# A change to a kernel

A Trainium2 kernel in Tile. Each change is traced through the code before it is run; then its result is given, and at the end why.

## The inputs

From the reference program:

~~~python
D_MODEL = 1024
BATCH = 1
SEQ = 256
DEPTH = 4
GRID_W = 64
CTX_LEN = 256
N_MIXERS = 4
N_GM = (DEPTH + 3) // 4
N_AT = (DEPTH + 2) // 4
N_HY = (DEPTH + 1) // 4
N_SSD = DEPTH // 4
NORM_EPS = 1e-6
FFN_HIDDEN = -(-8 * D_MODEL // (3 * 256)) * 256
GM_CHUNK = 128
GM_WIDTH = 2 * D_MODEL
GM_GROUPS = 8
AT_HEAD_DIM = 64
AT_Q_HEADS = D_MODEL // AT_HEAD_DIM
AT_KV_HEADS = 4
AT_Q_BLOCK = 128
ROPE_THETA = 10000.0
HY_ORDER = 2
HY_SHORT = 3
HY_BANDS = 16
HY_EMB = 1 + 2 * HY_BANDS
HY_FILT_W = 64
HY_FILT_OUT = 2 * (HY_ORDER - 1) * D_MODEL
HY_TARGET = 1e-2
HY_FAST_PCT = 0.3
HY_SLOW_PCT = 1.5
HY_MAX_DECAY = math.log(HY_TARGET) / HY_FAST_PCT
HY_MIN_DECAY = math.log(HY_TARGET) / HY_SLOW_PCT
SSD_INNER = 2 * D_MODEL
SSD_HEAD_DIM = 64
SSD_HEADS = SSD_INNER // SSD_HEAD_DIM
SSD_GROUPS = 4
SSD_STATE = 128
SSD_CONV = 3
SSD_CHUNK = 128
SSD_CONV_DIM = SSD_INNER + 2 * SSD_GROUPS * SSD_STATE
SSD_PROJ = SSD_INNER + SSD_CONV_DIM + 2 * SSD_HEADS
F32 = jnp.float32
~~~

The reference program's inputs, by name, type and shape:

~~~text
x: float32 [1, 256, 1024]
c: float32 [1, 1024]
ctx: float32 [1, 256, 1024]
c_ctx: float32 [1024]
norm1_g: float32 [4, 1024]
norm2_g: float32 [4, 1024]
mod_w: float32 [4, 1024, 6144]
mod_b: float32 [4, 6144]
ffn_w_in: float32 [4, 1024, 5632]
ffn_w_out: float32 [4, 2816, 1024]
final_g: float32 [1024]
gm_w_in: float32 [1, 1024, 4096]
gm_ln_g: float32 [1, 2048]
gm_ln_b: float32 [1, 2048]
gm_ws: float32 [1, 8, 128, 128]
gm_bs: float32 [1, 8, 128]
gm_w_out: float32 [1, 2048, 1024]
at_w_qkv: float32 [1, 1024, 1536]
at_q_g: float32 [1, 64]
at_k_g: float32 [1, 64]
at_w_out: float32 [1, 1024, 1024]
hy_w_in: float32 [1, 1024, 3072]
hy_conv_w: float32 [1, 3, 3072]
hy_conv_b: float32 [1, 3072]
hy_filt_w1: float32 [1, 33, 64]
hy_filt_b1: float32 [1, 64]
hy_filt_w2: float32 [1, 64, 64]
hy_filt_b2: float32 [1, 64]
hy_filt_w3: float32 [1, 64, 2048]
hy_filt_freq: float32 [1, 64]
hy_skip: float32 [1, 1024]
hy_w_out: float32 [1, 1024, 1024]
ssd_w_in: float32 [1, 1024, 5184]
ssd_conv_w: float32 [1, 3, 3072]
ssd_conv_b: float32 [1, 3072]
ssd_a_log: float32 [1, 2, 32]
ssd_dt_bias: float32 [1, 2, 32]
ssd_d_skip: float32 [1, 32]
ssd_norm_g: float32 [1, 2048]
ssd_w_out: float32 [1, 2048, 1024]
~~~

## The kernel

This version passes the check below. Parts that the changes do not touch are left out, as marked.

~~~python
import math
import numpy as np
import concourse.bass as bass
import concourse.tile as tile
from concourse import mybir
F32 = mybir.dt.float32
BF16 = mybir.dt.bfloat16
F32R = mybir.dt.float32r
I32 = mybir.dt.int32
AF = mybir.ActivationFunctionType
ALU = mybir.AluOpType
AX = mybir.AxisListType
P = 128
D = 1024
KT = D // P
SEQ = 256
CTX = 256
T = SEQ + CTX
DEPTH = 4
EPS = 1e-6
FFN = 2816
FT = FFN // P
GW = 2048
HEADS, KVH, HD = 16, 4, 64
SI = 2048
SG, SN, SH = 4, 128, 32
AHEAD = 100
LAG = 3
class Trunk:
    def __init__(self, tc, I, stack):
        self.tc, self.nc, self.I = tc, tc.nc, I
        nc = self.nc
        E = stack.enter_context
        self.cp = E(tc.tile_pool(name="consts", bufs=1))
        self.xp = E(tc.tile_pool(name="xres", bufs=1))
        self.wp = E(tc.tile_pool(name="wring", bufs=3))
        self.mp_guard = tc.tile_pool(name="modw", bufs=3, side="right")
        self.mp = self.mp_guard.__enter__()
        self.hp = E(tc.tile_pool(name="hmod", bufs=1))
        self.tp = E(tc.tile_pool(name="tmp", bufs=2))
        self.dp = E(tc.tile_pool(name="dram", bufs=1, space=bass.MemoryType.DRAM))
        self.spec = self.dp.tile([2, P, 2, 2, 512], F32, name="spec")
        self.pm = E(tc.tile_pool(name="pmm", bufs=8, space=bass.MemoryType.PSUM))
        self.modT, self.G = {}, {}
        self.soon, self.R, self.H, self.rest = [], None, None, None
        self.fill(iter(()), 0.0)
    def tmp(self, cols=T, dt=F32, tag="t", bufs=4):
        return self.tp.tile([P, cols], dt, tag=tag, bufs=bufs, name=tag)
    def psum(self):
        return self.pm.tile([P, 512], F32, tag="mm", name="mm")
    def load(self, name, shape, pool=None, tag=None):
        t = (pool or self.cp).tile(list(shape), F32, tag=tag or name, name=name)
        (self.nc.gpsimd if pool else self.nc.sync).dma_start(t, self.I[name])
        return t
    def setup(self):
        nc = self.nc
        cs = self.load("cT", [P, KT, 2])
        self.ident = self.load("ident", [P, P])
        self.ones = self.cp.tile([P, P], F32, tag="ones", name="ones")
        nc.vector.memset(self.ones, 1.0)
        self.cst = self.cp.tile([P, KT, 32], F32, tag="cst", name="cst")
        nc.vector.memset(self.cst, 0.0)
        nc.scalar.activation(self.cst[:, :, 0:2], cs, AF.Silu)
    def setup_x(self):
        self.x = []
        for k in range(KT):
            t = self.xp.tile([P, T], F32, tag=f"x{k}", name=f"x{k}")
            self.nc.sync.dma_start(t, self.I["xT"][k])
            self.x.append(t)
        self.modb = self.load("modb", [P, DEPTH, 48, 2])
        self.ng = self.load("ng", [P, DEPTH, 2, KT, 2])
        self.fg = self.load("fg", [P, KT])
    def setup_c(self):
        nc = self.nc
        self.cbc = self.mp.tile([P, 2, D], F32, tag="cbc", name="cbc", bufs=1)
        for v in range(2):
            for h in range(2):
                ps = self.psum()
                for j in range(4):
                    nc.tensor.matmul(ps[:, j * P:(j + 1) * P],
                                     self.cst[:, 4 * h + j, v:v + 1].to_broadcast([P, P]), self.ident,
                                     start=True, stop=True)
                nc.scalar.copy(self.cbc[:, v, h * 512:(h + 1) * 512], ps)
    def mod_tiles(self, i):
        if i not in self.modT:
            self.modT[i] = self.cp.tile([P, 48, 2], F32, tag="modT", name="modT", bufs=2)
            self.G[i] = self.cp.tile([P, 2, KT, 2], F32, tag="modG", name="modG", bufs=2)
        return self.modT[i], self.G[i]
    def mod_gain(self, i, n):
        m, g = self.mod_tiles(i)
        v = 32 if n else 8
        self.nc.vector.scalar_tensor_tensor(g[:, n], m[:, v:v + 8, :], 1.0, self.ng[:, i, n], ALU.add, ALU.mult)
    def mod_weights(self, pool):
        self.wm = {}
        for kt in range(KT):
            for h in range(2):
                src = self.I["modw0"][kt, h]
                if kt < 4:
                    w = pool.tile([P, 1024], F32, tag="wm0", name="wm0", bufs=8)
                    self.nc.sync.dma_start(w, src)
                    w = [w[:, :512], w[:, 512:]]
                else:
                    w = [self.hp.tile([P, 512], F32, tag=f"h{e}{2 * (kt - 4) + h}", name="wm0") for e in "hl"]
                    for j in range(2):
                        self.nc.sync.dma_start(w[j], src[:, j * 512:(j + 1) * 512])
                self.wm[kt, h] = w
                yield
    def mod_first(self):
        nc = self.nc
        m, g = self.mod_tiles(0)
        ps = self.psum()
        for kt in range(KT):
            for h in range(2):
                for jj in range(2):
                    j = 2 * h + jj
                    nc.tensor.matmul(ps[32 * j:32 * j + 32, :], self.cst[:, kt, :], self.wm[kt, h][jj],
                                     start=(kt == 0), stop=(kt == KT - 1))
                yield
        s = self.tmp(tag="sq", bufs=3)
        nc.scalar.copy(s, ps)
        pt = self.psum()
# ... lines 122 to 125 left out
            pt.rearrange("p (b j v) -> p j b v", b=4, j=4)[:, :, :, 0:2],
            self.modb[:, 0, 0:16, :].rearrange("p (j b) v -> p j b v", j=4), ALU.add)
        self.mod_gain(0, 0)
    def start(self, pool):
        self.setup()
        self.setup_c()
        filters, weights, first = self.filters(pool), self.mod_weights(pool), self.mod_first()
        run = lambda gen, n: [next(gen, None) for _ in range(n)]
        run(filters, 1)
        run(weights, 2)
        run(filters, 2)
        run(weights, 3)
        self.setup_x()
        run(weights, 11)
        run(first, 5)
        for n in range(5, 16):
            run(first, 1)
            if n == 15:
                r = self.rstd_rows(self.x, T, D, pool=False)
            if n > 7:
                run(filters, 1)
        with self.tc.high_priority(AHEAD):
            run(first, 1)
            self.R = self.rstd_cast(r, T)
        self.H = self.normed(0, 0)
        run(filters, 20)
    def mod(self, i, feats=range(48)):
        nc = self.nc
        m, g = self.mod_tiles(i)
        for f in feats:
            w = self.mp.tile([P, D], F32, tag="wmod", name="wmod", bufs=2)
            nc.sync.dma_start(w, self.I["modwT"][i, f])
            for v in range(2):
                u = self.mp.tile([P, D], BF16, tag="modu", name="modu", bufs=1)
                nc.vector.scalar_tensor_tensor(u, w, 1.0, self.cbc[:, v], ALU.mult, ALU.mult, accum_out=m[:, f, v:v + 1])
                if v == 1 and f % 8 == 7:
                    s = slice(f - 7, f + 1)
                    nc.vector.tensor_tensor(m[:, s], m[:, s], self.modb[:, i, s], ALU.add)
                    if f in (15, 39):
                        self.mod_gain(i, f // 32)
                yield
    def fill(self, steps, rate):
        self.filler, self.rate, self.credit = steps, rate, 0.0
    def fill_rest(self):
        for _ in self.filler:
            pass
    def mod_done(self):
        self.mp_guard.__exit__(None, None, None)
    def vec(self, i, v):
        return self.modT[i][:, v * 8:(v + 1) * 8, :]
    def rsqrt(self, m):
        nc = self.nc
        n = m.shape[-1]
        y = self.tp.tile([P, 2, 32], F32, tag="rs", name="rs", bufs=4)
        t, q = y[:, 0, :n], y[:, 1, :n]
        nc.vector.tensor_scalar(t.bitcast(I32), m.bitcast(I32), 1, None, ALU.logical_shift_right)
        nc.vector.tensor_scalar(t.bitcast(I32), t.bitcast(I32), -1, 0x5F3759DF, ALU.mult, ALU.add)
        for _ in range(3):
            nc.vector.tensor_tensor(q, t, t, ALU.mult)
            nc.vector.scalar_tensor_tensor(q, m, -0.5, q, ALU.mult, ALU.mult)
            nc.vector.scalar_tensor_tensor(t, q, 1.5, t, ALU.add, ALU.mult)
        return t
    def rstd_rows(self, tiles, n, count, pool=True):
        nc = self.nc
        for k, t in enumerate(tiles):
            sq = self.tmp(tag="sq", bufs=3)[:, :n]
            nc.scalar.activation(sq, t, AF.Square)
            left = len(tiles) - 1 - k
            if k == 0:
                acc = sq
            elif left:
                new = self.tmp(tag="sqa", bufs=1)[:, :n] if k == 1 else acc
                (nc.gpsimd if pool and left > 1 else nc.vector).tensor_tensor(new, acc, sq, ALU.add)
                acc = new
        return self.rstd_sums(acc, sq, count)
    def rstd_sums(self, acc, sq, count):
        nc = self.nc
        ps = self.psum()
        nt = sq.shape[-1] // P
        m = self.tp.tile([P, 2, 4], F32, tag="ms", name="ms", bufs=2)[:, :, :nt]
        for c, src in ((0, acc), (4, sq)):
            for t in range(nt):
                nc.tensor.matmul(ps[:, c + t:c + t + 1], src[:, t * P:(t + 1) * P], self.ones[:, 0:1], start=True, stop=True)
            if c == 0:
                nc.vector.tensor_scalar(m[:, 0], ps[:, :nt], 1.0 / count, EPS, ALU.mult, ALU.add)
# ... lines 211 to 213 left out
    def rstd_cast(self, r, n):
        R = []
        for t in range(n // P):
            if t % 2 == 0:
                R.append(self.psum()[:, :256])
            self.nc.tensor.matmul(R[-1][:, t % 2 * P:(t % 2 + 1) * P], r[:, t:t + 1].to_broadcast([P, P]), self.ident,
                                  start=True, stop=True)
        return R
    def rstd(self, tiles, n, count):
        return self.rstd_cast(self.rstd_rows(tiles, n, count), n)
    def normed(self, i, which, c0=0, c1=T):
        if self.H:
            H, self.H = self.H, None
            return H
        R, self.R = self.R or self.rstd([x[:, c0:c1] for x in self.x], c1 - c0, D), None
        H = self.hmod()
        for k in range(KT):
            for s in range(c0 // 256, c1 // 256):
                self.modulate(i, which, H[k], k, s, R[s - c0 // 256])
        return H
    def hmod(self):
        return [[self.hp.tile([P, T], F32R, tag=f"h{e}{k}", name=f"h{e}{k}") for e in "hl"] for k in range(KT)]
    def modulate(self, i, which, h, k, s, r):
        nc = self.nc
        c = slice(s * 256, s * 256 + 256)
        b, g = self.vec(i, 3 * which)[:, k, s:s + 1], self.G[i][:, which, k, s:s + 1]
        x, hi, lo = [a[:, c] for a in (self.x[k], *h)]
        t = self.tmp(tag="t")[:, :256]
        if k % 2 == 0:
            nc.vector.scalar_tensor_tensor(t, x, g, r, ALU.mult, ALU.mult)
            nc.scalar.activation(hi, t, AF.Identity, bias=b)
            nc.vector.scalar_tensor_tensor(lo, t, b, hi.bitcast(F32), ALU.add, ALU.subtract)
        else:
            nc.vector.tensor_tensor(t, x, r, ALU.mult)
            nc.scalar.activation(hi, t, AF.Identity, bias=b, scale=g)
            nc.scalar.activation(t, t, AF.Identity, bias=b, scale=g)
            nc.gpsimd.tensor_tensor(lo, t, hi.bitcast(F32), ALU.subtract)
    def split(self, hi, lo, src):
        self.nc.scalar.copy(hi, src)
        return self.nc.vector.tensor_tensor(lo, src, hi.bitcast(F32), ALU.subtract)
    def wpiece(self, aps, cols, into=None):
        nc = self.nc
        n = len(aps) * cols
        with self.tc.high_priority(AHEAD):
            raw = self.wp.tile([P, 1024], F32, tag="raw", name="raw")
            for j, ap in enumerate(aps):
                nc.sync.dma_start(raw[:, j * cols:(j + 1) * cols], ap)
            his, los = into or [[self.wp.tile([P, 1024], F32R, tag=t, name=t, bufs=2)] for t in ("whi", "wlo")]
            wd = his[0].shape[-1]
            for j in range(0, n, wd):
                e = min(n, j + wd)
                ins = self.split(his[j // wd][:, :e - j], los[j // wd][:, :e - j], raw[:, j:e])
        self.credit += self.rate
        with self.tc.issue_after(ins.ins):
# ... lines 268 to 271 left out
    def mm3(self, out, sh, sl, mh, ml, start, stop):
        nc = self.nc
        nc.tensor.matmul(out, sh, mh, start=start, stop=False)
        nc.tensor.matmul(out, sh, ml, start=False, stop=False)
        nc.tensor.matmul(out, sl, mh, start=False, stop=stop)
    def later(self, steps):
        self.soon.append(steps)
    def run_later(self, now=None):
        if now is None:
            now, self.soon = self.soon, []
        for g in now:
            if next(g, self) is not self:
                self.soon.append(g)
    def flush(self):
        while self.soon:
            self.run_later()
    def gemm(self, w, nk, groups, rhs, n, evac, mts=2, ps=None, ks=None, lead=False, first=False):
        ks = ks or range(nk)
        groups = list(groups)
        for gs in [groups[:2]] * lead + [[g] for g in groups[2 * lead:]]:
            kc = 1024 // (mts * P * len(gs))
            pg = ps or [self.psum() for _ in range(mts * len(gs))]
            for k0 in range(ks[0], ks[-1] + 1, kc):
# ... lines 295 to 297 left out
                R = [rhs(k0 + kk) for kk in range(kn)]
# ... lines 299 to 347 left out
        ps = [self.psum() for _ in range(4)]
# ... lines 349 to 362 left out
    def tail(self, i, v, w, nk, groups, halves, rhs, nxt, spare, H=None, mts=2):
# ... lines 364 to 366 left out
        def early(g, ps):
            res(g, ps)
            for k in range(g * mts, (g + 1) * mts):
                sq = self.tmp(tag="sq", bufs=3) if k else acc
                nc.scalar.activation(sq, self.x[k], AF.Square)
                if k:
                    nc.gpsimd.tensor_tensor(acc, acc, sq, ALU.add)
# ... lines 374 to 377 left out
        held, ps, sqs, R = {}, {}, {}, {}
        half = lambda s: slice(s * 256, s * 256 + 256)
        def load(j):
            g, k0 = pieces[j]
            cols = min(kc, nk - k0) * mts * P
            held[j] = self.wpiece([w[g][:, k0 * mts * P:k0 * mts * P + cols]], cols,
                                  spare[j // 2 % 2] if j % 2 else None)
# ... lines 385 to 400 left out
        def rstd(s):
            R[s] = self.rstd_sums(acc[:, half(s)], sqs[s], D)
        def cast(s):
            R[s] = self.rstd_cast(R[s], 256)[0]
        def modulate(s, ks):
            for k in ks:
                self.modulate(*nxt, H[k], k, s, R[s])
        def rest():
            rstd(1)
            yield
            cast(1)
            modulate(1, range(KT))
            yield
# ... lines 414 to 423 left out
        H = H or self.hmod()
# ... lines 425 to 428 left out
    def residual(self, i, v, c0, c1):
        nc = self.nc
        gate = self.vec(i, v)
        def evac(g, ps):
            for m in range(len(ps)):
                k = len(ps) * g + m
                for s in range(2):
                    a, b = max(c0, s * 256), min(c1, s * 256 + 256)
                    if a < b:
                        nc.vector.scalar_tensor_tensor(self.x[k][:, a:b], ps[m][:, a - c0:b - c0],
                                                       gate[:, k, s:s + 1], self.x[k][:, a:b], ALU.mult, ALU.add)
        return evac
    def gmlp(self, i):
        nc = self.nc
        GC, NG = 4, 8
        with self.tc.tile_pool(name="gmlp", bufs=1, reuse_waits="tile") as gp:
# ... lines 445 to 448 left out
            bs = gp.tile([P, NG, P], F32, tag="bs", name="bs")
            nc.gpsimd.dma_start(bs, self.I["gm_bs"].partition_broadcast(P))
            H = self.normed(i, 0)
            V = [gp.tile([P, GW], F32, tag=f"v{t}", name=f"v{t}") for t in range(4)]
            st = [gp.tile([P, 4, 6], F32, tag=f"st{t}", name=f"st{t}") for t in range(4)]
            def evac_v(c, ps):
                for t in range(4):
                    s = V[t][:, c * 512:(c + 1) * 512]
                    nc.scalar.activation(s, ps[t], AF.Gelu)
                    nc.vector.bn_stats(st[t][:, c, :], s)
                if c == 0:
                    self.fill(self.mod(i, range(16, 48)), 2.5)
            rs = gp.tile([P, NG, P], F32, tag="rs", name="rs")
            def row_sums():
                for j in range(2):
                    ps = self.psum()
                    nc.tensor.matmul(ps, self.ones, wsT[:, 4 * j:4 * j + 4, :].rearrange("p a b -> p (a b)"),
                                     start=True, stop=True)
                    nc.scalar.copy(rs[:, 4 * j:4 * j + 4, :].rearrange("p a b -> p (a b)"), ps)
                yield
            self.later(row_sums())
            self.gemm_tok(self.I["gm_wv"], KT, range(4), H, range(4), evac_v)
            for t in range(4):
                mv = gp.tile([P, 2], F32, tag="mv", name="mv", bufs=2)
# ... lines 473 to 478 left out
            Y = []
            U = {}
            def mix(c):
# ... lines 482 to 486 left out
                tb = gp.tile([P, P], F32, tag="tb", name="tb", bufs=2)
# ... lines 488 to 495 left out
            def evac_u(g, ps):
                for m in range(2):
                    c = 2 * g + m
                    U[c] = gp.tile([P, T], F32, tag=f"u{c}", name=f"u{c}")
                    nc.scalar.activation(U[c], ps[m], AF.Gelu)
                while len(Y) < min(2 * g, (0, 1, 3, 5, 8, 10, 12, 14)[g]):
                    mix(len(Y))
# ... lines 503 to 506 left out
            Z = [[self.hp.tile([P, T], F32R, tag=f"h{e}{k}", name=f"y{e}{k}") for e in "hl"] for k in range(8)]
            for j in range(2):
                quad = [gp.tile([P, 4, T], F32R, tag=f"v{2 * j + e}", name=f"z{j}{e}") for e in range(2)]
# ... lines 510 to 513 left out
            spare = [[[gp.tile([P, T], F32R, tag=f"u{4 * j + 2 * e + n}", name="spare") for n in range(2)]
                      for e in range(2)] for j in range(2)]
            self.tail(i, 2, self.I["gm_wo"], 16, [0], [1], lambda k: Z[k], (i, 1), spare, mts=4)
    def attn(self, i):
        nc = self.nc
        H = self.normed(i, 0)
        with self.tc.tile_pool(name="attn", bufs=1, reuse_waits="tile") as ap:
            A = lambda shape, tag, dt=F32, bufs=1: ap.tile(shape, dt, tag=tag, name=tag, bufs=bufs)
# ... lines 522 to 537 left out
            V = [[A([P, 2 * KVH + 1, HD], f"v{a}{t}", F32R) for a in "hl"] for t in range(4)]
# ... lines 539 to 542 left out
            def sums(m, ps, nh):
                sq = self.tmp(tag="sq", bufs=3)[:, :nh * HD]
                nc.scalar.activation(sq, ps, AF.Square)
                nc.vector.tensor_reduce(m, sq.rearrange("p (h d) -> p h d", h=nh), AX.X, ALU.add)
# ... lines 547 to 586 left out
            def rstd(m):
                nc.vector.tensor_scalar(m, m, 1.0 / HD, EPS, ALU.mult, ALU.add)
                return self.rsqrt(m.rearrange("p h t -> p (h t)")).rearrange("p (h t) -> p h t", t=4)
            def queries(c):
                m = A([P, 8, 4], "m4", bufs=2)
                held = []
                place = [[[self.mp.tile([P, D], F32R, tag="wmod", name="wq", bufs=2)] for _ in range(2)],
# ... lines 594 to 610 left out
            def turn_q(c, t, rot):
                cols = slice(t * P, (t + 1) * P)
                pt = self.psum()
                for j in range(4):
                    nc.tensor.transpose(pt[:, j * P:(j + 1) * P], rot[:, j * P:(j + 1) * P], self.ident)
                p4 = pt.rearrange("p (h t) -> p h t", h=4)
                for o in range(2):
                    u, w = slice(64 * o, 64 * o + 64), slice(64 - 64 * o, 128 - 64 * o)
                    q = qT[2 * c + o][:, :, cols]
                    nc.scalar.copy(q[u], p4[u])
                    nc.vector.tensor_tensor(q[w], p4[u], q[u].bitcast(F32), ALU.subtract)
                yield
            def turn_k(kd):
                for t in range(4):
                    pt = self.psum()
                    cols = slice(t * P, (t + 1) * P)
                    for j in range(KVH):
                        nc.tensor.transpose(pt[:, j * P:(j + 1) * P], kd[t][:, j * P:(j + 1) * P], self.ident)
                    self.split(kT[0][:, :, cols], kT[1][:, :, cols], pt.rearrange("p (h t) -> p h t", h=KVH))
                yield
            O = []
            def scores(h):
# ... lines 633 to 638 left out
                for t in range(4):
# ... lines 640 to 643 left out
                    nc.tensor.matmul(p, qq, kl[:, :n], start=False, stop=True)
                    ps.append(p)
                nc.vector.tensor_reduce(m[:, 0, 0:2], pc.rearrange("p (t k) -> p t k", t=2), AX.X, ALU.max)
                for t in (2, 3):
# ... lines 648 to 650 left out
                raw = self.wp.tile([P, 1024], F32, tag="raw", name="raw")
                for t in range(4):
                    p = A([P, 256], "p256", bufs=6) if t < 2 else raw[:, (t - 2) * T:(t - 1) * T]
                    nc.scalar.activation(p, ps[t], AF.Exp, bias=m[:, 1, t:t + 1], scale=sc[:, t:t + 1],
                                         accum_out=m[:, 2, t:t + 1])
                    out.append(p)
                nc.vector.reciprocal(m[:, 3], m[:, 2])
                for t in range(4):
                    if t == 3:
                        nc.vector.tensor_scalar(out[t], out[t], m[:, 3, t:t + 1], None, ALU.mult)
                    else:
                        nc.gpsimd.tensor_tensor(out[t], out[t], m[:, 3, t:t + 1].to_broadcast(out[t].shape), ALU.mult)
                return out
            pieces = ((0, 0, 2, (0, 1)), (1, 0, 4, (2, 3)), (1, 2, 4, (2, 3)))
            def turn(p, piece, h, l):
                _, k0, _, ts = piece
                pt = self.psum()
                for j in range(4):
                    k = k0 + j // 2
                    nc.tensor.transpose(pt[:, j * P:(j + 1) * P], p[ts[j % 2]][:, k * P:(k + 1) * P], self.ident)
                self.split(h, l, pt)
                return h, l
            def values(h, ps, piece, xh, xl):
                s, k0, k1, _ = piece
                o = h % 2
                for k in (k0, k0 + 1):
                    w = 2 * (h // 4) + 1 - o
                    vh, vl = [v[:, w:w + 2].rearrange("p a d -> p (a d)") for v in V[k]]
                    c = slice((k - k0) * 256, (k - k0) * 256 + 256)
                    self.mm3(ps[s][:, :256], vh, vl, xh[:, c], xl[:, c], o == 0 and k == 0, o == 1 and k == k1 - 1)
            S, X = {}, {}
            queue = lambda n: A([P, 4, T], f"q{n}", F32R)
# ... lines 683 to 688 left out
            for h in range(2, HEADS + 3):
# ... lines 690 to 693 left out
                tn, vl = h - 2, h - 3
                if vl >= 0 and vl % 2 == 0:
                    ps = [self.psum(), self.psum()]
                if 0 <= tn < HEADS:
                    bufs = [(A([P, T], "pth", F32R, 2), A([P, T], "ptl", F32R, 2))]
                    hl = [self.wp.tile([P, 1024], F32R, tag=n, name=n, bufs=2) for n in ("whi", "wlo")]
                    bufs += [[x[:, n * T:(n + 1) * T] for x in hl] for n in range(2)]
                for n, piece in enumerate(pieces):
                    if vl >= 0:
                        values(vl, ps, piece, *X.pop((vl, n)))
                    if 0 <= tn < HEADS:
                        X[tn, n] = turn(S[tn], piece, *bufs[n])
                if vl > 0 and vl % 2 == 1:
                    j = vl // 2
                    O.append((self.hp.tile([P, T], F32R, tag=f"hh{j}", name=f"oh{j}"),
                              self.hp.tile([P, T], F32R, tag=f"hl{j}", name=f"ol{j}")))
                    for a in range(2):
                        c = slice(a * 256, a * 256 + 256)
                        self.split(O[j][0][:, c], O[j][1][:, c], ps[a][:, :256])
            self.tail(i, 2, self.I["at_wo"], KT, [0, 1], [2, 3], lambda k: O[k], (i, 1), spare(0))
    def dwconv(self, out, ps, w, b, streams):
        nc = self.nc
        nc.scalar.activation(out, ps, AF.Identity, bias=b, scale=w[:, 1:2])
        o = out.rearrange("p (s t) -> p s t", s=streams)
        x = ps.rearrange("p (s t) -> p s t", s=streams)
        nc.vector.scalar_tensor_tensor(o[:, :, 1:], x[:, :, :255], w[:, 0:1], o[:, :, 1:], ALU.mult, ALU.add)
        nc.vector.scalar_tensor_tensor(o[:, :, :255], x[:, :, 1:], w[:, 2:3], o[:, :, :255], ALU.mult, ALU.add)
    def sine(self, out, ps, bias, freq, pool):
        nc = self.nc
        a = pool.tile([64, SEQ], F32, tag="sa", name="sa")
        k = pool.tile([64, SEQ], F32, tag="sk", name="sk")
        nc.vector.tensor_scalar(a, ps, bias, freq, ALU.add, ALU.mult)
        nc.vector.tensor_scalar(k, a, 1.0 / (2.0 * math.pi), 12582912.0, ALU.mult, ALU.add)
        nc.vector.tensor_scalar(k, k, -12582912.0, None, ALU.add)
        nc.vector.scalar_tensor_tensor(a, k, -6.28125, a, ALU.mult, ALU.add)
        nc.vector.scalar_tensor_tensor(a, k, -(2.0 * math.pi - 6.28125), a, ALU.mult, ALU.add)
        nc.vector.tensor_scalar(a, a, 3.1415925, -3.1415925, ALU.min, ALU.max)
        nc.scalar.activation(out, a, AF.Sin)
    def tables(self, pool, name, tag):
        raw = self.wp.tile([P, 1024], F32, tag="raw", name="raw")[:, :512]
        self.nc.sync.dma_start(raw, self.I[name])
        hl = [pool.tile([P, 512], F32R, tag=f"{tag}{e}", name=f"{tag}{e}") for e in "hl"]
        self.split(hl[0], hl[1], raw)
        return [a.rearrange("p (a b c) -> p a b c", a=2, b=2) for a in hl]
    def dft(self, F, c, src):
        out = []
        for p in range(2):
            ps = self.psum()
            self.mm3(ps, F[0][:, p, c], F[1][:, p, c], src[p][0], src[p][1], True, True)
            out.append(ps)
        return out
    def filters(self, pf):
        nc, I = self.nc, self.I
        ft = pf.tile([33, SEQ], F32, tag="ft", name="ft")
        w1 = pf.tile([33, 64], F32, tag="w1", name="w1")
        w2 = pf.tile([64, 64], F32, tag="w2", name="w2")
        w3 = pf.tile([64, 2 * D], F32, tag="w3", name="w3")
        fv = pf.tile([64, 3], F32, tag="fv", name="fv")
        tm = pf.tile([P, 2], F32, tag="tm", name="tm")
        sk = pf.tile([1, D], F32, tag="sk_", name="sk_")
        dl = self.wp.tile([P, D], F32, tag="raw", name="raw")
        dec = pf.tile([P, 2, D], F32, tag="dec", name="dec")
        for t, n in ((ft, "hy_ft"), (w1, "hy_w1"), (w2, "hy_w2"), (fv, "hy_fv"), (tm, "hy_tm"), (sk, "hy_sk")):
            nc.sync.dma_start(t, I[n])
        nc.gpsimd.dma_start(dl, I["hy_dl"].partition_broadcast(P))
        h1 = pf.tile([64, SEQ], F32, tag="h1", name="h1")
        h2 = pf.tile([64, SEQ], F32, tag="h2", name="h2")
        ps = self.psum()
        nc.tensor.matmul(ps[:64, :SEQ], w1, ft, start=True, stop=True)
        self.sine(h1, ps[:64, :SEQ], fv[:, 0:1], fv[:, 2:3], pf)
        yield
        nc.sync.dma_start(w3, I["hy_w3"])
        ps = self.psum()
        nc.tensor.matmul(ps[:64, :SEQ], w2, h1, start=True, stop=True)
        self.sine(h2, ps[:64, :SEQ], fv[:, 1:2], fv[:, 2:3], pf)
        yield
        for tt in range(2):
            nc.scalar.activation(dec[:, tt], dl, AF.Exp, scale=tm[:, tt:tt + 1])
        F = self.tables(pf, "hy_F", "F")
        yield
        for c in range(2):
            cc = slice(c * 512, c * 512 + 512)
            taps = []
            for tt in range(2):
                kk = []
                for d in range(2):
                    ps = self.psum()
                    nc.tensor.matmul(ps, h2[:, tt * P:(tt + 1) * P], w3[:, d * D + c * 512:d * D + c * 512 + 512],
                                     start=True, stop=True)
                    k = pf.tile([P, 512], F32, tag=f"k{d}", name=f"k{d}")
                    nc.vector.tensor_tensor(k, ps, dec[:, tt, cc], ALU.mult)
                    if tt == 0 and d == 0:
                        nc.vector.tensor_tensor(k[0:1, :], k[0:1, :], sk[:, cc], ALU.add)
                    if tt == 0 and d == 1:
                        nc.gpsimd.memset(k[0:1, :], 0.0)
                    kk.append(k)
                two = []
                for n, op in enumerate((ALU.add, ALU.subtract)):
                    ks = self.tmp(tag="t")
                    nc.gpsimd.tensor_tensor(ks, kk[0], kk[1], op)
                    hl = [pf.tile([P, 512], F32R, tag=f"ks{n}{tt}{e}", name=f"ks{n}{tt}{e}") for e in "hl"]
                    self.split(hl[0], hl[1], ks)
                    two.append(hl)
                taps.append(two)
                yield
            for n in range(2):
                e, o = self.dft(F, n, [taps[0][n], taps[1][n]])
                odd = self.tmp(tag="t")
                nc.scalar.copy(odd, o)
                for f, op in enumerate((ALU.add, ALU.subtract)):
                    k = pf.tile([P, 512], F32, tag="ko", name="ko", bufs=2)
                    nc.vector.tensor_tensor(k, e, odd, op)
                    nc.scalar.dma_start(self.spec[c, :, n, f], k)
                yield
    def hyena(self, i):
        nc = self.nc
        I = self.I
        H = self.normed(i, 0)
        with self.tc.tile_pool(name="hyena", bufs=1, reuse_waits="tile") as pa:
            B = lambda tag, dt=F32, bufs=1: pa.tile([P, T], dt, tag=tag, name=tag, bufs=bufs)
            cw = self.load("hy_cw", [P, 24, 3], pool=pa)
            cb = self.load("hy_cb", [P, 24], pool=pa)
            F = self.tables(pa, "hy_F", "F")
            G = self.tables(pa, "hy_G", "G")
            U, X0 = {}, {}
            rhs = lambda k: H[k]
            spareK = lambda: [[pa.tile([P, 2, 2, 1, 256], F32R, tag="K", name="K", bufs=2)
                               .rearrange("p a b c d -> p (a b c d)")] for e in range(2)]
            spare = [spareK(), [[B(f"y{2 * e + n}", F32R) for n in range(2)] for e in range(2)]]
            def evac_u(g, ps):
                c = self.tmp(tag="t")
                U[g] = B("u", bufs=6)
                self.dwconv(c, ps[0], cw[:, 8 + g], cb[:, 8 + g:9 + g], 2)
                self.dwconv(U[g], ps[1], cw[:, 16 + g], cb[:, 16 + g:17 + g], 2)
                nc.gpsimd.tensor_tensor(U[g], U[g], c, ALU.mult)
                if g % 2 == 1:
                    self.later(conv(g // 2))
            def conv(q):
                Kc = pa.tile([P, 2, 2, 1, 256], F32, tag="K", name="K", bufs=2)
                nc.sync.dma_start(Kc[:, :, :, 0], self.spec[q // 2][:, :, :, q % 2 * 256:q % 2 * 256 + 256])
                blocks = [(s, j) for s in range(2) for j in range(2)]
                both = lambda ap: ap.rearrange("p (s c) -> p s c", s=2)
                gain = lambda c, f: Kc[:, c, f].to_broadcast([P, 2, 256])
                uT = []
                for p in range(2):
                    pt = self.psum()
                    for n, (s, j) in enumerate(blocks):
                        u = U[2 * q + j][:, s * 256:s * 256 + 256].rearrange("p (t a) -> p a t", a=2)
                        nc.tensor.transpose(pt[:, n * P:(n + 1) * P], u[:, p], self.ident)
                    hl = B(f"uh{p}", F32R), B(f"ul{p}", F32R)
                    self.split(hl[0], hl[1], pt)
                    uT.append(hl)
                yield
                X = {}
                for c in range(2):
                    e, o = self.dft(F, c, uT)
                    odd = self.tmp(tag="t")
                    nc.scalar.copy(odd, o)
                    for f, op in enumerate((ALU.add, ALU.subtract)):
                        X[c, f] = B(f"x{c}{f}")
                        nc.vector.tensor_tensor(X[c, f], e, odd, op)
                Y2 = {}
                for c in range(2):
                    for f in range(2):
                        a, b = [B(f"u{e}{f}") if c else self.tmp(tag="t") for e in "hl"]
                        nc.vector.tensor_tensor(both(a), both(X[0, f]), gain(c, f), ALU.mult)
                        nc.vector.tensor_tensor(both(b), both(X[1, f]), gain(1 - c, f), ALU.mult)
                        nc.gpsimd.tensor_tensor(a, a, b, ALU.add if c else ALU.subtract)
                        Y2[c, f] = a
                yield
                Z = {}
                for c in range(2):
                    for p, op in enumerate((ALU.add, ALU.subtract)):
                        z = B(f"x{c}{p}")
                        nc.vector.tensor_tensor(z, Y2[c, 0], Y2[c, 1], op)
                        Z[c, p] = B(f"zh{2 * c + p}", F32R), B(f"zl{2 * c + p}", F32R)
                        self.split(*Z[c, p], z)
                yield
                yt = []
                for p in range(2):
                    ps = self.psum()
                    for c in range(2):
                        self.mm3(ps, G[0][:, c, p], G[1][:, c, p], *Z[c, p], c == 0, c == 1)
                    yt.append(B(f"yt{p}"))
                    nc.scalar.copy(yt[p], ps)
                yield
                for n, (s, j) in enumerate(blocks):
                    if n % 2 == 0:
                        pair = self.psum()
# ... lines 883 to 887 left out
            def evac_0(g, ps):
                for m in range(2):
                    k = 2 * g + m
                    X0[k] = B("x0", bufs=4) if k > 3 else self.tmp(tag="t")
                    self.dwconv(X0[k], ps[m], cw[:, k], cb[:, k:k + 1], 2)
                    if k < 4:
                        nc.gpsimd.tensor_tensor(Y[k], Y[k], X0[k], ALU.mult)
            self.lead(I["hy_wu"], range(2), H, evac_u, spare)
            Y = [B(f"y{k}") for k in range(KT)]
            self.gemm(I["hy_wu"], KT, range(2, 8), rhs, T, evac_u, first=True)
            self.gemm(I["hy_w0"], KT, range(4), rhs, T, evac_0, first=True)
            self.flush()
            Z = []
            for k in range(KT):
                hl = (self.hp.tile([P, T], F32R, tag=f"hh{k}", name=f"zh{k}"),
                      self.hp.tile([P, T], F32R, tag=f"hl{k}", name=f"zl{k}"))
                if k > 3:
                    nc.vector.tensor_tensor(Y[k], Y[k], X0[k], ALU.mult)
                self.split(hl[0], hl[1], Y[k])
                Z.append(hl)
            spare = [spareK(), [[B(t, F32R) for t in ("Fh", "Fl")], [B(t, F32R) for t in ("Gh", "Gl")]]]
            self.tail(i, 2, I["hy_wo"], KT, [0, 1], [2, 3], lambda k: Z[k], (i, 1), spare)
# ... lines 910 to 924 left out
    def ssd(self, i):
        nc, I, tc = self.nc, self.I, self.tc
        NX = SI // P
        H = self.normed(i, 0)
        full = lambda k: H[k]
        lat = lambda k: (H[k][0][:, CTX:], H[k][1][:, CTX:])
        with tc.tile_pool(name="ssd", bufs=1, reuse_waits="tile") as sp, \
                tc.tile_pool(name="ssdD", bufs=1, space=bass.MemoryType.DRAM) as dp:
            A = lambda shape, tag, bufs=1, dt=F32: sp.tile(shape, dt, tag=tag, name=tag, bufs=bufs)
            cw = self.load("ssd_cw", [P, 24, 3], pool=sp)
            cb = self.load("ssd_cb", [P, 24], pool=sp)
            dsk = self.load("ssd_dsk", [P, NX], pool=sp)
            ngm = self.load("ssd_ng", [P, NX], pool=sp)
            tri = [self.load(n, [P, P], pool=sp) for n in ("triF", "triR")]
# ... lines 939 to 947 left out
            rows = dp.tile([64, SEQ], F32, name="rows")
            def evac_dt(g, ps):
                d = A([P, T], "yo0")[:64]
                nc.scalar.copy(d, ps[0][:64])
                self.later(steps(d))
# ... lines 953 to 989 left out
            BF = [A([P, T], f"bf{g}") for g in range(SG)]
            BT = [A([P, SG * SN], f"bt{t}") for t in range(4)]
            CF = [A([P, SEQ], f"cf{g}") for g in range(SG)]
            def conv_silu(out, ps, j, streams):
                c = self.tmp(tag="t")[:, :256 * streams]
                self.dwconv(c, ps, cw[:, j], cb[:, j:j + 1], streams)
                nc.scalar.activation(out, c, AF.Silu)
            def turn_b():
                for t in range(4):
                    pt = self.psum()
                    for j in range(SG):
                        nc.tensor.transpose(pt[:, j * P:(j + 1) * P], BF[j][:, t * P:(t + 1) * P], self.ident)
                    nc.scalar.copy(BT[t], pt)
                yield
            def evac_b(g, ps):
                for m in range(2):
                    conv_silu(BF[2 * g + m], ps[m], 16 + 2 * g + m, 2)
                if g == 1:
                    self.later(turn_b())
            def evac_c(g, ps):
                for m in range(2):
                    conv_silu(CF[2 * g + m], ps[m], 20 + 2 * g + m, 1)
            XF, ZF, YN, M = {}, {}, {}, {}
            def evac_x(g, ps):
                for m in range(2):
                    j = 2 * g + m
                    XF[j] = A([P, SEQ], "xf", bufs=8)
                    xc = A([P, SEQ], "xc", bufs=2)
                    c = self.tmp(tag="t")
                    self.dwconv(c, ps[m], cw[:, j], cb[:, j:j + 1], 2)
                    nc.scalar.activation(xc, c[:, :CTX], AF.Silu)
                    nc.scalar.activation(XF[j], c[:, CTX:], AF.Silu)
                    self.later(turn_x(j, xc))
                if g == 1:
                    self.later(weights(0))
            def turn_x(j, xc):
                pt = self.psum()
                for t in range(4):
                    nc.tensor.transpose(pt[:, t * P:(t + 1) * P], (xc, XF[j])[t // 2][:, (t % 2) * P:(t % 2 + 1) * P],
                                        self.ident)
                nc.scalar.copy(XT[j // 4][:, :, (j % 4) * P:(j % 4 + 1) * P], pt.rearrange("p (t c) -> p t c", t=4))
                yield
            def evac_z(g, ps):
                for m in range(2):
                    ZF[2 * g + m] = A([P, SEQ], "zf", bufs=5)
                    nc.scalar.activation(ZF[2 * g + m], ps[m], AF.Silu)
                if g % 2 == 0:
                    self.later(scan(g // 2))
            def per_head(ap, n):
                return ap.rearrange("p (h d) -> p h d", d=1).to_broadcast([P, 8, n])
            def heads(ap):
                return ap.rearrange("p (h d) -> p h d", h=8)
# ... lines 1042 to 1073 left out
            def scan(g):
                hs = hsl(g)
                xt = [XT[g][:, t] for t in range(4)]
                def state(ps, d, ts):
                    for n, t in enumerate(ts):
                        xw = A([P, 512], "xw", bufs=2)
                        nc.gpsimd.tensor_tensor(heads(xw), heads(xt[t]), per_head(wst[:, t, hs[d]], HD), ALU.mult)
                        nc.tensor.matmul(ps, BT[t][:, g * SN:(g + 1) * SN], xw, start=(n == 0), stop=(n == len(ts) - 1))
# ... lines 1082 to 1130 left out
                R = self.rstd_cast(r, SEQ)
# ... lines 1132 to 1138 left out
            XT = [A([P, 4, 512], "xt", bufs=2) for _ in range(SG)]
# ... lines 1140 to 1144 left out
            Y = {}
            def split_y(q):
                hi, lo = [self.hp.tile([P, 2, SEQ], F32R, tag=f"h{s}{q // 2}", name=f"y{s}{q // 2}")
                          for s in "hl"] if q % 2 == 0 else Y[q - 1][2:]
                self.split(hi[:, q % 2], lo[:, q % 2], YN[q])
                Y[q] = (hi[:, q % 2], lo[:, q % 2], hi, lo)
# ... lines 1151 to 1161 left out
    def final(self, out):
        nc = self.nc
        R = self.rstd([x[:, CTX:] for x in self.x], SEQ, D)
        for k in range(KT):
            y = self.tmp(tag="t")[:, :SEQ]
            nc.vector.scalar_tensor_tensor(y, self.x[k][:, CTX:], self.fg[:, k:k + 1], R[0], ALU.mult, ALU.mult)
            nc.sync.dma_start(out[k], y)
    def ffn(self, i, c0=0, c1=T):
        nc = self.nc
        n = c1 - c0
        H = self.normed(i, 1, c0, c1)
        with self.tc.tile_pool(name=f"ffn{i}", bufs=1, reuse_waits="tile") as ap:
            A = []
            def evac(g, ps):
                sg = self.tmp(tag="t")[:, :n]
                nc.scalar.activation(sg, ps[0], AF.Silu)
                nc.vector.tensor_tensor(sg, ps[1], sg, ALU.mult)
                if g == 1 and i < DEPTH - 1:
                    self.fill(self.mod(i + 1), 96 / 56)
                hl = both(g)
                self.split(hl[:, 0], hl[:, 1], sg)
                A.append((hl[:, 0], hl[:, 1]))
            both = lambda g: ap.tile([P, 2, n], F32R, tag=f"a{g}", name=f"a{g}")
# ... lines 1185 to 1192 left out
            H = self.hmod()
            spare = [[[h[e][:, 256:] for h in H[4 * j:4 * j + 4]] for e in range(2)] for j in range(2)]
            self.tail(i, 5, w2, FT, range(3), [3], lambda k: A[k], (i + 1, 0), spare, H)
def feat_layout(w, cols):
    k = w.shape[0] // P
    out = []
    for c in cols:
        out.append(w[:, c].reshape(k, P, len(c)).transpose(1, 0, 2).reshape(P, -1))
    return np.ascontiguousarray(np.stack(out))
def rope_tables():
    f = np.float32
    t = np.arange(SEQ)
    inv = f(10000.0) ** (-np.arange(16, dtype=f) / f(16))
    ang = np.concatenate([(t // 64).astype(f)[:, None] * inv, (t % 64).astype(f)[:, None] * inv], -1)
    cs = np.stack([np.cos(ang), np.sin(ang)], 0).astype(f)
    return np.ascontiguousarray(cs.reshape(2, 2, P, 32).transpose(2, 0, 1, 3))
def hyena_tables():
# ... lines 1210 to 1213 left out
    F = fw.transpose(1, 0, 2, 3).reshape(P, 512).astype(f)
    G = (fw / 256.0).transpose(3, 2, 0, 1).reshape(P, 512).astype(f)
# ... lines 1216 to 1223 left out
def host(inp):
    g = lambda n: np.asarray(inp[n])
    A = {}
# ... lines 1227 to 1284 left out
def trunk(tc, I, stages):
    from contextlib import ExitStack
    with ExitStack() as stack:
        K = Trunk(tc, I, stack)
        stages(K)
def whole(K, out):
    with K.tc.tile_pool(name="start", bufs=1, reuse_waits="tile") as pool:
        K.start(pool)
    for i, mixer in enumerate((K.gmlp, K.attn, K.hyena, K.ssd)):
        if i == DEPTH - 1:
            K.mod_done()
        mixer(i)
        K.ffn(i, CTX if i == DEPTH - 1 else 0)
    K.final(out)
def kernel(**inputs):
# ... lines 1300 to 1303 left out
    I = {n: nc.dram_tensor(f"in_{n}", a.shape, mybir.dt.from_np(a.dtype), kind="ExternalInput").ap()
         for n, a in arrays.items()}
    out = nc.dram_tensor("out_0_dram", (KT, P, SEQ), F32, kind="ExternalOutput").ap()
# ... lines 1307 to 1312 left out
~~~

## The check

Each version is built for the chip and then run in the instruction-level simulator with its race detector on. The run must end, and the outputs must be finite and agree with the reference within bounds. A version can fail by a data race, a semaphore race, a deadlock, NaN or inf, wrong values, a read of memory that it has not written, or a refusal by the build. The simulator fills memory that was never written with NaN and refuses most reads of bytes that still belong to an earlier tile. Tile gives a tile its slot at its first write; tiles of one tag take their slots in the order in which the code first writes them, while other ready work may be reordered; a deadlock over slots is found when the kernel is built.

## Change 1, to the kernel above

~~~diff
--- before.py
+++ after.py
@@ -25,6 +25,7 @@
 SI = 2048
 SG, SN, SH = 4, 128, 32
 AHEAD = 100
+PLAN = (-4, 5, -2, 5, -1, 0, 1, -1)
 LAG = 3
 class Trunk:
     def __init__(self, tc, I, stack):
@@ -96,7 +97,8 @@
             for h in range(2):
                 src = self.I["modw0"][kt, h]
                 if kt < 4:
-                    w = pool.tile([P, 1024], F32, tag="wm0", name="wm0", bufs=8)
+                    place, tag = ((self.wp, "whi"), (self.wp, "wlo"), (self.mp, "wmod"), (pool, "wm0"))[kt]
+                    w = place.tile([P, 1024], F32, tag=tag, name="wm0", bufs=2)
                     self.nc.sync.dma_start(w, src)
                     w = [w[:, :512], w[:, 512:]]
                 else:
@@ -138,12 +140,13 @@
         self.setup_x()
         run(weights, 11)
         run(first, 5)
-        for n in range(5, 16):
-            run(first, 1)
-            if n == 15:
+        for n in PLAN:
+            if n == 0:
                 r = self.rstd_rows(self.x, T, D, pool=False)
-            if n > 7:
-                run(filters, 1)
+            elif n > 0:
+                run(first, n)
+            else:
+                run(filters, -n)
         with self.tc.high_priority(AHEAD):
             run(first, 1)
             self.R = self.rstd_cast(r, T)
@@ -771,40 +774,41 @@
             nc.scalar.activation(dec[:, tt], dl, AF.Exp, scale=tm[:, tt:tt + 1])
         F = self.tables(pf, "hy_F", "F")
         yield
+        taps, out = {}, []
+        for c, p in ((0, 0), (0, 1), (1, 0), (1, 1)):
+            cc = slice(c * 512, c * 512 + 512)
+            kk = []
+            for d in range(2):
+                ps = self.psum()
+                nc.tensor.matmul(ps, h2[:, p * P:(p + 1) * P], w3[:, d * D + c * 512:d * D + c * 512 + 512],
+                                 start=True, stop=True)
+                k = pf.tile([P, 512], F32, tag=f"k{d}", name=f"k{d}")
+                nc.vector.tensor_tensor(k, ps, dec[:, p, cc], ALU.mult)
+                if p == 0 and d == 0:
+                    nc.vector.tensor_tensor(k[0:1, :], k[0:1, :], sk[:, cc], ALU.add)
+                if p == 0 and d == 1:
+                    nc.gpsimd.memset(k[0:1, :], 0.0)
+                kk.append(k)
+            for n, op in enumerate((ALU.add, ALU.subtract)):
+                ks = self.tmp(tag="t")
+                nc.gpsimd.tensor_tensor(ks, kk[0], kk[1], op)
+                hl = [pf.tile([P, 512], F32R, tag=f"ks{c}{n}{p}{e}", name=f"ks{e}") for e in "hl"]
+                self.split(hl[0], hl[1], ks)
+                taps[c, n, p] = hl
+            yield
         for c in range(2):
-            cc = slice(c * 512, c * 512 + 512)
-            taps = []
-            for tt in range(2):
-                kk = []
-                for d in range(2):
-                    ps = self.psum()
-                    nc.tensor.matmul(ps, h2[:, tt * P:(tt + 1) * P], w3[:, d * D + c * 512:d * D + c * 512 + 512],
-                                     start=True, stop=True)
-                    k = pf.tile([P, 512], F32, tag=f"k{d}", name=f"k{d}")
-                    nc.vector.tensor_tensor(k, ps, dec[:, tt, cc], ALU.mult)
-                    if tt == 0 and d == 0:
-                        nc.vector.tensor_tensor(k[0:1, :], k[0:1, :], sk[:, cc], ALU.add)
-                    if tt == 0 and d == 1:
-                        nc.gpsimd.memset(k[0:1, :], 0.0)
-                    kk.append(k)
-                two = []
-                for n, op in enumerate((ALU.add, ALU.subtract)):
-                    ks = self.tmp(tag="t")
-                    nc.gpsimd.tensor_tensor(ks, kk[0], kk[1], op)
-                    hl = [pf.tile([P, 512], F32R, tag=f"ks{n}{tt}{e}", name=f"ks{n}{tt}{e}") for e in "hl"]
-                    self.split(hl[0], hl[1], ks)
-                    two.append(hl)
-                taps.append(two)
-                yield
             for n in range(2):
-                e, o = self.dft(F, n, [taps[0][n], taps[1][n]])
+                e, o = self.dft(F, n, [taps[c, n, p] for p in range(2)])
                 odd = self.tmp(tag="t")
                 nc.scalar.copy(odd, o)
                 for f, op in enumerate((ALU.add, ALU.subtract)):
-                    k = pf.tile([P, 512], F32, tag="ko", name="ko", bufs=2)
+                    k = pf.tile([P, 512], F32, tag="ko", name="ko", bufs=8)
                     nc.vector.tensor_tensor(k, e, odd, op)
-                    nc.scalar.dma_start(self.spec[c, :, n, f], k)
-                yield
+                    out.append((c, n, f, k))
+                yield
+        for c, n, f, k in out:
+            nc.scalar.dma_start(self.spec[c, :, n, f], k)
+        yield
     def hyena(self, i):
         nc = self.nc
         I = self.I
~~~

### Trace

1. The diff, in order.
   - A module constant `PLAN = (-4, 5, -2, 5, -1, 0, 1, -1)` is added.
   - `mod_weights`: the eight [P,1024] F32 tiles of kt 0..3 leave `wm0` (8 slots). They go in pairs to `whi` and `wlo` in `self.wp`, `wmod` in `self.mp` and `wm0` in the start pool, each with `bufs=2`.
   - `start`: the loop over 5..15 becomes a walk over PLAN. It reorders steps of `first`, `filters` and the `rstd_rows` call.
   - `filters`: all four tap blocks now come before the four transform blocks. The ks tags gain `c` (16 instead of 8), `ko` goes from 2 to 8 slots, and the `spec` DMAs move to one final step.

2. Do the step counts still finish `mod_first` where its result is needed? It yields 8 x 2 = 16 times. `run(first, 5)` takes 5, and PLAN adds 5 + 5 + 1 = 11, so 16 are taken. The 16th `next` issues kt 7, h 1, the matmuls with `stop=(kt == KT - 1)`. The `run(first, 1)` under high priority then resumes at `s = self.tmp(tag="sq", bufs=3)` and runs to `self.mod_gain(0, 0)`. `self.normed(0, 0)`, which reads modT and G, follows it.

3. Steps of `filters`: 3 before the taps, 4 taps, 4 transforms and 1 after the DMAs, 12 in all. `start` takes 1 + 2 = 3, then PLAN takes 4 + 2 + 1 + 1 = 8, total 11. `run(filters, 20)` resumes after the last transform, runs the loop over `out`, meets the final yield and exhausts the generator. All eight stores are therefore emitted inside the start pool's scope.

4. PLAN by hand: `-4` makes taps (0,0), (0,1), (1,0), (1,1). 5 runs `first` steps 6..10. `-2` transforms c 0, n 0 and 1. 5 runs steps 11..15. `-1` is c 1, n 0. 0 calls `rstd_rows`. 1 is step 16. The last `-1` is c 1, n 1. `r` is assigned before `self.rstd_cast(r, T)`. `self.x` is filled by `self.setup_x()` before PLAN begins.

5. Are the weights intact when read? `self.wm[kt, h]` holds halves of each tile. kt 0 fills both `whi` slots with h 0 and 1; kt 1 does so for `wlo`, kt 2 for `wmod`, kt 3 for `wm0`. Two tiles meet two slots, so no weight DMA waits for another weight's slot. Within `start`, `tables` takes `raw` and pool tags Fh and Fl, `setup_c` takes `cbc`, and `dl` takes `raw`; none is a borrowed tag. Weight steps are 2 + 3 + 11 = 16, all issued before `run(first, 5)`. The first rival writers of `whi`, `wlo` and `wmod` are `wpiece` and `mod`, traced in gmlp after the last `mod_first` matmul.

6. Could a high-priority `wpiece` overtake those matmuls? It writes `whi` and `wlo`, and priority only reorders ready work. Its slot is not free until the tile's readers have released it. Those readers need only weight DMAs and `self.cst`, neither of which waits on a wpiece, so no cycle forms. Sizes match: 1024 x 4 = 4096 bytes for both F32 and F32R, and `wmod` is [P, D] with D = 1024. Slot counts agree with the other users' `bufs=2`.

7. `ko`: c 2 x n 2 x f 2 = 8 tiles are written before any is read by a DMA. With fewer than 8 slots the ninth-style wait would block forever; 8 tiles in 8 slots leave no wait. Each list entry stores its own `k`, `c`, `n`, `f`, so the final loop sends each tile to the right `self.spec[c, :, n, f]`.

8. Taps: the first trip (0,0) multiplies by `dec[:, 0, 0:512]`, adds `sk` on row 0 for d 0 and clears row 0 for d 1. Trip (0,1) does neither. The last, (1,1), uses dec row 1, columns 512..1023. This matches the old tt loop. k0 and k1 have one slot; their readers are the two gpsimd combinations of the same trip, so the next trip's write waits only backward in the program. The ks tags are distinct in c, n, p and e: 16 tiles, each with its own slot, surviving until the transforms. Without `c` in the tag, c 1 would have wanted the c 0 slots before the transforms had read them.

9. Transform: `[taps[c, n, p] for p in range(2)]` gives `dft` the pairs `src[p][0]`, `src[p][1]`, as the former `taps[0][n], taps[1][n]` did. F is indexed by n as before. `e` and `odd` feed the add and subtract unchanged. Tag `t` has 4 slots, with at most two live here in program order.

10. PSUM: the accumulator of `mod_first` stays open across PLAN. Tap matmuls use two tiles per trip, each transform two, the norm sums one; the casts add two after the accumulator has been copied. At no program point do more than 8 need to be live. Slots come from a free pool, so a long-lived tile does not block a ring. Could another group's start clear the accumulator's written bits? The Trainium skill, in "PSUM — Partial Sum Buffer", limits that clearing to the bank and quadrants written. Every tile of tag `mm` is 512 x 4 = 2048 bytes, a whole bank, so another tile cannot touch it. The accumulator's own four starts at kt 0 fall in separate quadrants, `32 * j`.

11. `sq`: `rstd_rows` now precedes step 16, but the only `sq` tile of `mod_first` comes in step 17, so its order against the norm squares is unchanged. Lines of `rstd_sums` and `mod_first` are left out; the printed parts show no new dependence.

12. Space. Start pool in bytes:
    - ft 1024, w1 256, w2 256, w3 8192, fv and tm 64 padded, sk_ 4096, dec 8192
    - h1, h2, sa, sk 4096; k0, k1 4096
    - ks 16 x 2048 = 32768, ko 16384, F 4096, wm0 8192

    That is 91712, up 4096 from before (+16384 ks, +12288 ko, -24576 wm0).

    Outer pools: consts 5216, xres 16384, wring 28672, modw 8192 + 8192 + 2048 = 18432, hmod 32768, tmp 8192 + 6144 + 2048 + 1024 + 64 = 17472; sum 118944. The total is 210656. The Trainium skill, in "SBUF — State Buffer", gives about 208 KiB usable, 212992 bytes, leaving 2336. A tag in an omitted line could eat into this; the printed tags fit.

13. The late stores: `nc.scalar.dma_start` reads `k` in SBUF and writes DRAM, legal from the scalar queue without a cast. They follow the `normed` activations in program order, and those do not depend on them. Nothing reads `spec` before `conv` in hyena, whose sync DMA is tracked against these writes on the same tile. The gmlp pool may reuse `ko` bytes, but the release of each `ko` tile depends on its DMA as an accessor.

14. Forecast. No certain fault appears. The riskiest access is the eight `ko` tiles held until the end, closed by `bufs=8`, together with the borrowed `whi`/`wlo` slots, closed by `bufs=2` and by every reader coming earlier than the first `wpiece`. What remains is the thin space margin of about 2.3 KiB, which would surface as a build refusal. The version is expected to pass.

Verdict before the run: it passes the check (chance of passing: 87 in 100).

### Result

The version passed the check.

## Why change 1 passed

A near version read memory that it had not written, or went out of bounds:

~~~text
RuntimeError: Attempt to read data for sbuf tensor modG_236 (id: 65) accessed memory that's uninitialized
~~~

From that version to this one:

~~~diff
--- before.py
+++ after.py
@@ -26,5 +26,5 @@
 SG, SN, SH = 4, 128, 32
 AHEAD = 100
-PLAN = (-4, 5, -2, 4, -1, 0, 1, -1)
+PLAN = (-4, 5, -2, 5, -1, 0, 1, -1)
 LAG = 3
 class Trunk:
~~~

`mod_first` yields 16 times (8 `kt` by 2 `h`). Only the next resumption runs its tail: `nc.scalar.copy(s, ps)`, the bias add and `self.mod_gain(0, 0)`, which writes the first gain tile. `start` takes 5 steps, and the three positive entries of `PLAN = (-4, 5, -2, 5, -1, 0, 1, -1)` add 11. The `run(first, 1)` under `high_priority` is therefore the 17th resumption, and it comes before `self.H = self.normed(0, 0)`.

With the near version's `4` the sum is 15. The last `run(first, 1)` then only issues the `kt` 7, `h` 1 matmuls and stops at the yield. `run` uses `next(gen, None)` and nothing later resumes `first`, so the shortfall is silent at tracing. `modulate` then reads `self.G[i][:, which, k, s:s + 1]`, a slice of a `modG` tile that nothing had written by then. The message names `modG_236`, and the two versions differ only in that `PLAN` entry. The deciding rule, that memory must be written before it is read, comes from the check and the message; the count comes from the code.

The other moves also hold. The eight `ko` slots and the new `ks` tags give every tile its own slot, and `run(filters, 20)` drains the deferred stores while the start pool is open.

On a chip. No chip run of this version is shown, and a pass in the simulator leaves that open.

The trace in hindsight. The forecast was right. Step 2 decided it: 5 + 11 = 16 yields, then the tail before `normed`, the count that the near version misses by one.

Step 6, "need only weight DMAs and `self.cst`": the matmuls also need the PSUM slot of `ps = self.psum()`.

Step 7, "would block forever": unsupported and not run. Each store needs only its own `k`, and ready work may be reordered.

Step 8, "their readers are the two gpsimd combinations": for p 0 the vector add of `sk` also reads `k[0:1, :]`.

Step 12 recounts to 210656 bytes, about 2,200 below the limit; the pass settles its doubt about space. Step 11 touched left-out lines of `mod_first` and `rstd_sums`. Step 14 ranked `ko` and the borrowed slots above the step count.

To carry over. When a schedule of generator steps is rewritten and exhausted or unfinished generators go unnoticed, add up the steps for each generator against its yields, and check that the code after the last yield is traced before the first reader of what it writes.
